# A change to a kernel

A Trainium2 kernel in Tile. Each change is traced through the code before it is run; then its result is given, and at the end why.

## The inputs

From the reference program:

~~~python
D_MODEL = 1024
BATCH = 1
SEQ = 256
DEPTH = 1
RET_HEADS = 4
RET_DK = 128
RET_DV = 256
RET_CHUNK = 128
ROPE_BASE = 10000.0
ATT_PATTERNS = ((128, 1), (512, 4), (2048, 16))
ATT_GROUPS = 3
ATT_HEADS_PER_GROUP = 4
ATT_HEADS = ATT_GROUPS * ATT_HEADS_PER_GROUP
ATT_DH = 128
ATT_QBLOCK = 128
REL_BUCKETS = 32
REL_MAX_EXACT = REL_BUCKETS // 2
REL_MAX_DIST = 2048
N_EXPERTS = 32
TOP_K = 4
D_EXPERT = D_MODEL
SWIGLU_LIMIT = 7.0
SWIGLU_ALPHA = 1.702
MOE_BLOCK = 128
EPS = 1e-6
GN_EPS = 1e-5
RET_QK_W = RET_HEADS * RET_DK
RET_V_W = RET_HEADS * RET_DV
ATT_W = ATT_HEADS * ATT_DH
ATT_OUT_W = ATT_HEADS_PER_GROUP * ATT_DH
IN_SPLITS = (RET_QK_W, RET_QK_W, RET_V_W, RET_V_W, ATT_W, ATT_W, ATT_W, D_MODEL, D_MODEL)
IN_W = 9728
DEPTH_2 = 2
N_MIXERS = 2
HEAD_DIM = 64
N_MIX_HEADS = 12
W_MIX = N_MIX_HEADS * HEAD_DIM
N_MEM_HEADS = 4
W_MEM = N_MEM_HEADS * HEAD_DIM
N_MEM = 256
GMLP_CHUNK = 128
MOBA_BLOCK = 256
MOBA_TOPK = 3
MOBA_Q_BLOCK = 64
LN_EPS = 1e-5
def setup_inputs(seed=0):
    out = dict(first_inputs(seed))
    for name, value in second_inputs(seed + 1).items():
        if name != "x":
            out[name + "_2"] = value
    return out
def setup_inputs(seed=0):
    import zlib
    import numpy as np
    out = dict(_drawn_inputs(seed))
    spreads = {}
    factors = {'g_mix': 4.208,
     'rel_bias': 5.609,
     'g_ffn': 3.565,
     'b_router': 5.51,
     'b_mlp1': 8.0,
     'b_mlp2': 45.157,
     'g_final': 2.715,
     'a_ln_v_g_2': 89.906,
     'a_ln_v_b_2': 91.574,
     'a_b_s_2': 8.948,
     'mem_2': 2.758,
     'w_mem_kv_2': 2.694}
    for name, (base, spread) in spreads.items():
        noise = np.random.default_rng([zlib.crc32(name.encode()), seed]).standard_normal(out[name].shape)
        drawn = base * np.exp(spread * noise) if base else spread * noise
        out[name] = __import__('jax').numpy.asarray(drawn.astype(out[name].dtype))
    for name, factor in factors.items():
        out[name] = (out[name] * factor).astype(out[name].dtype)
    return out
~~~

## The kernel

This version passes the check below. Parts that the changes do not touch are left out, as marked.

~~~python
import math
from contextlib import ExitStack, contextmanager
import numpy as np
import concourse.bass as bass
import concourse.tile as tile
from concourse import mybir
F32 = mybir.dt.float32
F32R = mybir.dt.float32r
I32 = mybir.dt.int32
U32 = mybir.dt.uint32
AF = mybir.ActivationFunctionType
OP = mybir.AluOpType
AX = mybir.AxisListType
PSUM = bass.MemoryType.PSUM
P = 128
T = 256
D = 1024
NEG = -1e30
RMS_EPS = 1e-6
NORM_EPS = 1e-5
ALPHA = 4.0 ** 0.25
DFF = 2816
SLOTS = 64
def _bucket(dist):
    small = dist < 16
    ratio = np.log(np.maximum(dist, 1).astype(np.float32) / np.float32(16)) / np.float32(math.log(128.0))
    large = np.minimum(16 + (ratio * np.float32(16)).astype(np.int32), 31)
    return np.where(small, dist, large)
def constants():
# ... lines 30 to 35 left out
    c["slots"] = np.tile(np.arange(64) + 1, (P, 2))
    c["experts"] = np.tile(np.arange(32), (P, 1))
# ... lines 38 to 79 left out
    def __init__(self):
        self.halves = []
    def __getitem__(self, ix):
        n = self.halves[0].shape[1]
        return self.halves[ix[1] // n][(ix[0], ix[1] % n) + tuple(ix[2:])]
class Weights:
    def __init__(self, tc, raw, nraw):
        self.nc, self.raw, self.nraw = tc.nc, raw, nraw
        self.plan, self.tiles, self.split_tiles, self.loads = [], {}, {}, []
        self.loaded = self.done = self.taken = 0
        self.ahead = 0
        self.parts = None
        self.tc, self.base = tc, None
        self.behind = {}
        self.extra = {}
        self.direct = set()
    @contextmanager
    def urgent(self):
        assert self.base is None
        self.base = self.tc.cur_priority
        with self.tc.high_priority():
            yield
        self.base = None
    def add(self, key, ap, whole=False):
        self.plan.append((key, ap, whole))
    def load_to(self, n):
        first = n - self.nraw
        for i in sorted(self.extra):
            n += first <= i <= n
        while self.loaded < min(n, len(self.plan)):
            ap = self.plan[self.loaded][1]
            k, f = ap.shape[1], ap.shape[2]
            t = self.extra[self.loaded] if self.loaded in self.extra else self.raw.tile([P, 2048], F32, name="raw")
            v = t[:, :k * f].rearrange("p (k f) -> p k f", f=f)
            self.loads.append(self.nc.sync.dma_start(v, ap))
            self.tiles[self.loaded] = v
            self.loaded += 1
    def split_half(self, i, half):
        if i in self.direct:
            self.split_tiles[i] = self.tiles[i], None
            return
        with self.tc.high_priority(offset=0 if self.base is None else self.tc.cur_priority - self.base):
            self.split_now(i, half)
    def split_now(self, i, half):
# ... lines 124 to 126 left out
        hi = self.parts.tile([P, 1024], F32R, name="whi")[:, :k * f].rearrange("p (k f) -> p k f", f=f)
        lo = self.parts.tile([P, 1024], F32R, name="wlo")[:, :k * f].rearrange("p (k f) -> p k f", f=f)
        with ExitStack() as es:
            for o in self.behind.pop((i, half), ()):
                es.enter_context(self.tc.issue_after(o.ins))
            self.nc.scalar.activation(hi, w, AF.Copy)
            self.nc.vector.tensor_tensor(lo, w, hi.bitcast(F32), OP.subtract)
        for p, t in zip(self.split_tiles.setdefault(i, (Part(), Part())), (hi, lo)):
            p.halves.append(t)
    def split_to(self, n):
        i = self.taken
        while n > 0 and i < len(self.plan):
            if not self.plan[i][2]:
                for half in range(2):
                    if n > 0 and 2 * i + half >= self.done:
                        self.load_to(i + self.nraw)
                        self.split_half(i, half)
# ... lines 144 to 149 left out
    def next(self, key):
        assert self.plan[self.taken][0] == key, (self.plan[self.taken][0], key)
        self.taken += 1
        return self.taken - 1
    def take_whole(self, key):
        self.load_to(self.taken + self.nraw)
        return self.tiles.pop(self.next(key))
    def take(self, key):
        self.split_to(self.ahead)
        return self.split_tiles.pop(self.next(key))
def body(tc, A, out, offs, dbg):
    nc = tc.nc
    V, S, PE = nc.vector, nc.scalar, nc.tensor
    ctx = ExitStack()
    ps = ctx.enter_context(tc.tile_pool(name="ps", bufs=4, space=PSUM))
    keep = ctx.enter_context(tc.tile_pool(name="keep", bufs=1))
    raw = ctx.enter_context(tc.tile_pool(name="rawp", bufs=6))
    sm = ctx.enter_context(tc.tile_pool(name="small", bufs=2))
    scratch = ctx.enter_context(tc.tile_pool(name="scratch", bufs=1, space=bass.MemoryType.DRAM))
    def bank(tag):
        return ps.tile([P, 512], F32, name="bank_" + tag, tag=tag)
    W = Weights(tc, raw, 6)
    def kpf(ap, c0, w, k0=0, kn=8):
        return ap[k0 * P:(k0 + kn) * P, c0:c0 + w].rearrange("(k p) f -> p k f", p=P)
    def plan_nat(key, ap, c0, w=512, kt=8):
        for k0 in range(0, kt, 4):
            W.add((key, k0), kpf(ap, c0, w, k0, min(4, kt - k0)), key[0] == "ada")
    w_ada, w_in = A["w_ada"][0], A["w_in"][0]
    ada_late = []
    ada_late += [4, 5, 10, 11, 6, 7, 8, 9]
    stage = []
    def want(kind, *a):
        stage.append((kind,) + a)
        if kind == "nat":
            plan_nat(a[0], a[1], a[2], 512, a[3] if len(a) > 3 else 8)
        elif kind == "sq":
            W.add((a[0], 0), kpf(a[1], a[2], 256))
    def late_ada(n=1):
        for _ in range(n):
            if ada_late:
                j = ada_late.pop(0)
                plan_nat(("ada", j), w_ada, j * 512)
                stage.append(("ada", j))
    for n, js in ((0, (0, 2)), (4, (1, 3))):
        for j in js:
            plan_nat(("ada", j), w_ada, j * 512)
        for q, c0 in (("rq", 0), ("rk", 512)):
            W.add((q, n), kpf(w_in, c0, 512, n, 4))
    for n, c0 in (("rv0", 1024), ("rv1", 1536), ("rg0", 2048), ("rg1", 2560)):
        want("nat", n, w_in, c0)
    for hp in range(2):
        for g in range(3):
            for n, c0 in (("aq", 3072), ("ak", 4608), ("av", 6144)):
                want("sq", (n, g, hp), w_in, c0 + g * 512 + hp * 256)
            if hp == 0 and g:
                late_ada(2)
    for h in range(2):
        want("nat", f"ga{h}", w_in, 7680 + 512 * h)
        want("nat", f"wro{h}", A["w_ret_o"][0], 512 * h)
    late_ada(2)
    for h in range(2):
        want("nat", f"gb{h}", w_in, 8704 + 512 * h)
        want("nat", f"wao{h}", A["w_att_o"][0], 512 * h, 4)
        if h == 0:
# ... lines 214 to 217 left out
    def plan_mem(i, kv):
        for n in kv:
            W.add((("m" + n, i), 0), kpf(A["w_mem_kv_2"][i], 256 * (n == "v"), 256))
    w1, w2 = A["w_mlp1"][0], A["w_mlp2"][0]
    jobs = []
# ... lines 223 to 229 left out
    for kind, e, c in jobs:
        if kind == "c":
            plan_nat((kind, e, c), w1[e], c * 512)
        else:
            for k0 in (4 * c, 4 * c + 2):
                W.add(((kind, e, c), k0), kpf(w2[e], 0, D, k0, 2))
    a_in, b_in = A["a_w_in_2"][0], A["b_w_in_2"][0]
    plan_mem(0, "k")
    plan_nat("av0", a_in, 768)
    plan_mem(0, "v")
    W.add(("av1", 0), kpf(a_in, 1280, 256))
    W.add(("aqm", 0), kpf(a_in, 1536, 256))
    plan_mem(1, "kv")
    plan_nat("au0", a_in, 0)
    W.add(("au1", 0), kpf(a_in, 512, 256))
    ffn_jobs = [("f", 0)] + [j for q in range(1, 10) for j in (("f", q), ("o", q - 1))]
    ffn_jobs[-1:] = [("f", 10), ("o", 8), ("o", 9), ("o", 10)]
    def plan_rest(i):
        for k0 in (0, 4):
            for h in range(2):
                W.add((("mo", i, h), k0), kpf(A["w_mix_out_2"][i], h * 512, 512, k0, 4))
        for kind, j in ffn_jobs:
            if kind == "f":
                W.add((("fg", i, j), 0), kpf(A["w_ffn_in_2"][i], j * 256, 256))
                W.add((("fu", i, j), 0), kpf(A["w_ffn_in_2"][i], DFF + j * 256, 256))
            else:
                W.add((("fo", i, j), 0), kpf(A["w_ffn_out_2"][i], 0, D, 2 * j, 2))
    plan_rest(0)
    for n, j in (("bv", 0), ("bv", 1), ("bqm", 0), ("bq", 0), ("bk", 0), ("bq", 1), ("bk", 1), ("bv", 2), ("bq", 2), ("bk", 2)):
        key = n if n == "bqm" else (n, j)
        W.add((key, 0), kpf(b_in, ("bq", "bk", "bv", "bqm").index(n) * 768 + j * 256, 256))
    plan_rest(1)
    def copy_s(o, i, **kw):
        return S.activation(o, i, AF.Copy, **kw)
    def split(hi, lo, src):
        return copy_s(hi, src), V.tensor_tensor(lo, src, hi.bitcast(F32), OP.subtract)
    def gemm_nat(key, xh, xl, w=512, kt=8, last=False):
        pss = [bank("a") for _ in range(2)]
        n = {0: 0, 1: 0}
        tot = kt * 3
        def mm(tb, xx, wpart):
            PE.matmul(pss[tb][:, :w], xx, wpart, start=n[tb] == 0, stop=n[tb] == tot - 1)
            n[tb] += 1
        def one(tb, k0, hi, lo, ks):
            for k in ks:
                xs = slice(tb * P, tb * P + P)
                mm(tb, xh[:, k0 + k, xs], hi[:, k])
                mm(tb, xh[:, k0 + k, xs], lo[:, k])
                mm(tb, xl[:, k0 + k, xs], hi[:, k])
        if last:
            us = []
            for k0 in range(0, kt, 4):
                us.append((k0, W.take((key, k0))))
                W.ahead = 2
            for tb in range(2):
                for k0, (hi, lo) in us:
                    one(tb, k0, hi, lo, range(4))
        else:
            for k0 in range(0, kt, 4):
                hi, lo = W.take((key, k0))
                for ks in ((0, 1), (2, 3)):
                    for tb in range(2):
                        one(tb, k0, hi, lo, ks)
        return pss
    def gemm_t(key, xh, xl, tag="a"):
        hi, lo = W.take((key, 0))
        b = bank(tag)
        v = b.rearrange("p (a t) -> p a t", t=T)
        for m in range(2):
            ms = slice(m * P, m * P + P)
            for k in range(8):
                PE.matmul(v[:, m], hi[:, k, ms], xh[:, k], start=k == 0, stop=False)
                PE.matmul(v[:, m], hi[:, k, ms], xl[:, k], start=False, stop=False)
                PE.matmul(v[:, m], lo[:, k, ms], xh[:, k], start=False, stop=k == 7)
        return v
    def after(*ops):
        es_ = ExitStack()
        for o in ops:
            es_.enter_context(tc.issue_after(o.ins))
        return es_
    def rows_each(w, v, tb, xh, xl):
        hi, lo = w
        ts = slice(tb * P, tb * P + P)
        for k in range(8):
            PE.matmul(v[:, tb], xh[:, k, ts], hi[:, k], start=k == 0, stop=False)
            PE.matmul(v[:, tb], xh[:, k, ts], lo[:, k], start=False, stop=False)
            PE.matmul(v[:, tb], xl[:, k, ts], hi[:, k], start=False, stop=k == 7)
    def gemm_v(key, xh, xl):
        w = W.take((key, 0))
        v = bank("a").rearrange("p (a t) -> p a t", t=T)
        for tb in range(2):
            rows_each(w, v, tb, xh, xl)
        return v
    def rsqrt(x, scale, eps, n):
        z = sm.tile([P, 16], F32, name="rs_z")[:, :n]
        t = sm.tile([P, 16], F32, name="rs_t")[:, :n]
        y = sm.tile([P, 16], F32, name="rs_y", bufs=4)[:, :n]
        V.tensor_scalar(z, x, scale, eps, OP.mult, OP.add)
        V.tensor_scalar(y.bitcast(I32), z.bitcast(I32), -0.5, float(0x5F1FFFF9), OP.mult, OP.add)
        za = sm.tile([P, 2], F32, name="rs_za")
        for i, (a, b) in enumerate(((0.703952253, 1.68191411), (0.5 * (1 + 3.2e-7), 1.5 * (1 + 3.2e-7)))):
            if n == 1:
                V.tensor_scalar(za[:, i:i + 1], z, -a, None, OP.mult)
                V.scalar_tensor_tensor(t, y, za[:, i:i + 1], y, OP.mult, OP.mult)
            else:
                V.scalar_tensor_tensor(t, y, -a, y, OP.mult, OP.mult)
                V.tensor_tensor(t, t, z, OP.mult)
            V.scalar_tensor_tensor(y, t, b, y, OP.add, OP.mult)
        return y
    cm = keep.tile([P, A["c_main"].shape[1]], F32, name="cm")
    def con(n):
        o, w = offs[n]
        return cm[:, o:o + w]
    ident = con("ident")
    x = keep.tile([P, 2, D], F32, name="x")
    gtf = keep.tile([P, D], F32, name="gtf")
    b1w = keep.tile([P, D], F32, name="b1w", tag="kv0")
    b1r = keep.tile([P, D], F32R, name="b1r", tag="kv1")
    x_rows = A["x"][0].rearrange("(b p) d -> p b d", p=P)
    def dump(name, ap):
        if name in dbg:
            nc.sync.dma_start(dbg[name], ap)
    es = ExitStack()
    pa = ctx.enter_context(tc.tile_pool(name="pa", bufs=1))
    W.parts = ctx.enter_context(tc.tile_pool(name="parts", bufs=6))
    W.ahead = 2
    pda = es.enter_context(tc.tile_pool(name="pda", bufs=1))
    hh = pa.tile([P, 8, T], F32R, name="hh", tag="hh")
    hl = pa.tile([P, 8, T], F32R, name="hl", tag="hl")
    reth = pa.tile([P, 8, T], F32R, name="reth", tag="reth")
    retl = pa.tile([P, 8, T], F32R, name="retl", tag="retl")
    rows = pda.tile([32, P], F32, name="rows", tag="rows")
# ... lines 362 to 365 left out
    b12 = pda.tile([P, 512], F32, name="b12")
# ... lines 367 to 372 left out
    cols = pda.tile([P, 32], F32, name="cols")
    V.tensor_copy(cols, b[:, :32])
    cs = pda.tile([P, 8], F32, name="cs")
# ... lines 376 to 378 left out
    def ada_cols(j, on_pe):
        ev = pda.tile([P, 512], F32, name="ada_ev", bufs=2)
        b = bank("b")
        n = 0
        for k0 in (0, 4):
            w = W.take_whole((("ada", j), k0))
            for k in range(4):
                c = cs[:, k0 + k:k0 + k + 1]
                if k0 + k in on_pe:
                    for q in range(4):
                        PE.matmul(b[:, n * 4 + q:n * 4 + q + 1], w[:, k, q * P:(q + 1) * P], c, start=True, stop=True)
                    n += 1
                elif k0 + k == 0:
                    V.tensor_scalar(ev, w[:, k], c, None, OP.mult)
                else:
                    V.scalar_tensor_tensor(ev, w[:, k], c, ev, OP.mult, OP.add)
        for q in range(4):
            PE.matmul(b[:, n * 4 + q:n * 4 + q + 1], ev[:, q * P:(q + 1) * P], con("ones")[:, :1], start=True, stop=True)
        if not n:
            return b[:, :4]
        r = pda.tile([P, 4], F32, name="ada_r", bufs=2)
        V.reduce_sum(r, b[:, :n * 4 + 4].rearrange("p (n q) -> p q n", q=4), AX.X)
        return r
    def ada_bcast(j, dst):
        ev = pda.tile([P, 512], F32, name="ada_ev", bufs=2)
        V.tensor_scalar(ev, b12, ident[:, j:j + 1], None, OP.mult)
        for k0 in (0, 4):
            w = W.take_whole((("ada", j), k0))
            for k in range(4):
                V.scalar_tensor_tensor(ev, w[:, k], cs[:, k0 + k:k0 + k + 1], ev, OP.mult, OP.add)
        b = bank("b")
        PE.matmul(b, con("ones"), ev, start=True, stop=True)
        copy_s(dst[:, (j % 2) * 512:(j % 2) * 512 + 512], b)
    sh_c = pda.tile([P, 8], F32, name="sh_c")
    sc_c = pda.tile([P, 8], F32, name="sc_c")
    def ada_shift(k0, on_pe):
        ks = slice(k0, k0 + 4)
        V.tensor_tensor(sh_c[:, ks], ada_cols(k0 // 4, on_pe), b_sh[:, ks], OP.add)
    def ada_scale(k0, on_pe):
        ks = slice(k0, k0 + 4)
        V.tensor_tensor(sc_c[:, ks], ada_cols(2 + k0 // 4, on_pe), b_sc[:, ks], OP.add)
        V.tensor_tensor(sc_c[:, ks], sc_c[:, ks], gmix[:, ks], OP.mult)
    ada_shift(0, (3, 7))
    er = ExitStack()
    pr = er.enter_context(tc.tile_pool(name="pr", bufs=1, reuse_waits="tile"))
    rot = pr.tile([P, 2, 2, P], F32, name="rot")
    dec = pr.tile([P, 4, 3, P], F32, name="dec")
    flip = pda.tile([P, P], F32, name="flip", tag="rows")
    ssq = pda.tile([P, 2], F32, name="ssq")
    xn = pa.tile([P, 2, D], F32, name="xn", tag="reth")
    xnT = pa.tile([P, 8, T], F32, name="xnT", tag="retl")
    for tb in range(2):
        S.activation(xn[:, tb], x[:, tb], AF.Square, accum_out=ssq[:, tb:tb + 1])
    rstd = rsqrt(ssq, 1.0 / D, RMS_EPS, 2)
    for tb in range(2):
        S.activation(xn[:, tb], x[:, tb], AF.Copy, scale=rstd[:, tb:tb + 1])
    def transpose_to(src, tag, k0):
        b = bank(tag).rearrange("p (k t) -> p k t", t=T)
        for tb in range(2):
            for k in range(2):
                PE.transpose(b[:, k, tb * P:tb * P + P], src[:, tb, (k0 + k) * P:(k0 + k + 1) * P], ident)
        return b
    for k0 in range(0, 8, 2):
        b = transpose_to(xn, "b", k0)
        copy_s(xnT[:, k0:k0 + 2], b)
    banks = {n: [bank("a") for _ in range(2)] for n in ("rq", "rk")}
    hT = xn.rearrange("p b d -> p (b d)").rearrange("p (k t) -> p k t", t=T)
    for k0 in (0, 4):
        with tc.high_priority():
            if k0:
                ada_shift(k0, ())
            ada_scale(k0, () if k0 else (7,))
            for k in range(k0, k0 + 4):
                last_s = S.activation(hh[:, k], xnT[:, k], AF.Identity, scale=sc_c[:, k:k + 1], bias=sh_c[:, k:k + 1])
                V.tensor_scalar(hT[:, k], xnT[:, k], sc_c[:, k:k + 1], sh_c[:, k:k + 1], OP.mult, OP.add)
                if k % 2:
                    kk = slice(k - 1, k + 1)
                    last_v = V.tensor_tensor(hl[:, kk], hT[:, kk], hh[:, kk].bitcast(F32), OP.subtract)
        if k0:
            with tc.issue_after(W.loads[9].ins):
                nc.sync.dma_start(rot, A["c_rot"])
            with tc.issue_after(W.loads[-1].ins):
                nc.sync.dma_start(dec, A["c_dec"])
                nc.sync.dma_start(flip, A["c_flip"])
                nc.sync.dma_start(b12[:12], A["b_ada"][0].rearrange("(j f) -> j f", f=512))
                nc.sync.dma_start(cm[:, 2 * P:], A["c_main"][:, 2 * P:])
        for n in ("rq", "rk"):
            with ExitStack() as es_:
                es_.enter_context(tc.issue_after(last_v.ins))
                if n == "rk":
                    es_.enter_context(tc.issue_after(last_s.ins))
                hi, lo = W.take((n, k0))
            if n == "rk":
                W.ahead = 2 + 4 * (k0 // 4)
            for ks in ((0, 1), (2, 3)):
                for tb in range(2):
                    ts = slice(tb * P, tb * P + P)
                    for k in ks:
                        PE.matmul(banks[n][tb], hh[:, k0 + k, ts], hi[:, k], start=k0 + k == 0, stop=False)
                        PE.matmul(banks[n][tb], hl[:, k0 + k, ts], hi[:, k], start=False, stop=False)
                    for k in ks:
                        PE.matmul(banks[n][tb], hh[:, k0 + k, ts], lo[:, k], start=False, stop=k0 + k == 7)
    late = {}
    def ada_late_step(j):
        if j == 4:
            late["gta"] = pt.tile([P, D], F32, name="gta")
        if j == 6:
            late["ss"] = pa.tile([P, 2, D], F32, name="ss", tag="reth")
        ada_bcast(j, gtf if j >= 10 else late["gta"] if j < 6 else late["ss"][:, j // 2 - 3])
        if j >= 8 and j < 10:
            hs = slice(j % 2 * 512, j % 2 * 512 + 512)
            g = pt.tile([P, 512], F32, name="gff", tag="aqT" if j == 8 else "akT")
            nc.scalar.dma_start(g, A["g_ffn"][:, hs].to_broadcast([P, 512]))
            s2 = late["ss"][:, 1, hs]
            V.scalar_tensor_tensor(s2, s2, 1.0, g, OP.add, OP.mult)
    cb = pr.tile([35, 512], F32, name="cb", tag="rot_r")[:, :396]
    cb2 = pr.tile([35, 12], F32, name="cb2")
    nc.scalar.dma_start(cb, A["c_bias"])
# ... lines 497 to 500 left out
    fsb = pr.tile([12, 384], F32, name="fsb", tag="rsc", bufs=2)
    copy_s(fsb, fb[:12, :384])
    fdr = scratch.tile([12, 384], F32, name="fdr")
    nc.scalar.dma_start(fdr, fsb)
    qkT = {}
    for n in ("rq", "rk"):
        pss = banks[n]
        qkT[n] = pr.tile([P, 4, T], F32, name=n + "T")
        for tb in range(2):
            pv = pss[tb].rearrange("p (h a d) -> p h a d", h=4, a=2)
            r = pr.tile([P, 512], F32, name="rot_r", tag="rot_r")
            r2 = pr.tile([P, 512], F32, name="rot_r2", tag="rot_r2")
            r2v = r2.rearrange("p (h a d) -> p h a d", h=4, a=2)
            V.tensor_tensor(r.rearrange("p (h d) -> p h d", h=4), pss[tb].rearrange("p (h d) -> p h d", h=4),
                            rot[:, 0, tb][:, None, :].to_broadcast([P, 4, P]), OP.mult)
            for a in range(2):
                V.tensor_tensor(r2v[:, :, a], pv[:, :, 1 - a],
                                rot[:, 1, tb, a * 64:a * 64 + 64][:, None, :].to_broadcast([P, 4, 64]), OP.mult)
            V.tensor_tensor(r, r, r2, OP.add)
            b = bank("b")
            for h in range(4):
                PE.transpose(b[:, h * P:h * P + P], r[:, h * P:h * P + P], ident)
            copy_s(qkT[n][:, :, tb * P:tb * P + P], b.rearrange("p (h t) -> p h t", h=4))
    rv = pa.tile([P, 2, D], F32, name="rv", tag="x1")
    rg = pa.tile([P, 2, D], F32, name="rg", tag="x2")
    for h in range(2):
        pss = gemm_nat(f"rv{h}", hh, hl)
        for tb in range(2):
            copy_s(rv[:, tb, h * 512:h * 512 + 512], pss[tb])
    for h in range(2):
        pss = gemm_nat(f"rg{h}", hh, hl)
        for tb in range(2):
            S.activation(rg[:, tb, h * 512:h * 512 + 512], pss[tb], AF.Silu)
    def ret_heads(hp):
        scs = []
        for h in (2 * hp, 2 * hp + 1):
            b = bank("b")
            PE.matmul(b[:, :T], qkT["rk"][:, h, :P], qkT["rq"][:, h], start=True, stop=True)
            PE.matmul(b[:, T:T + P], qkT["rk"][:, h, P:], qkT["rq"][:, h, P:], start=True, stop=True)
            sc = pr.tile([P, 3, P], F32, name="rsc", tag="rsc", bufs=2)
            V.tensor_tensor(sc.rearrange("p a t -> p (a t)"), b[:, :384],
                            dec[:, h].rearrange("p a t -> p (a t)"), OP.mult)
            scs.append(sc)
        st = pr.tile([P, 4, 6], F32, name="rst", bufs=2)
        mv = pr.tile([P, 4, 2], F32, name="rmv", bufs=2)
        ys = []
        for tb in range(2):
            y = bank("b")
            for a in range(2):
                vs = slice((2 * hp + a) * 256, (2 * hp + a + 1) * 256)
                ya = y[:, a * 256:(a + 1) * 256]
                if tb == 0:
                    PE.matmul(ya, scs[a][:, 0], rv[:, 0, vs], start=True, stop=True)
                else:
                    PE.matmul(ya, scs[a][:, 1], rv[:, 0, vs], start=True, stop=False)
                    PE.matmul(ya, scs[a][:, 2], rv[:, 1, vs], start=False, stop=True)
                V.bn_stats(st[:, tb * 2 + a], ya)
                V.bn_aggr(mv[:, tb * 2 + a], st[:, tb * 2 + a])
            ys.append(y)
        rs = rsqrt(mv[:, :, 1], 1.0, NORM_EPS, 4)
        for tb in range(2):
            for a in range(2):
                i = tb * 2 + a
                vs = slice((2 * hp + a) * 256, (2 * hp + a + 1) * 256)
                V.tensor_scalar(rg[:, tb, vs], rg[:, tb, vs], rs[:, i:i + 1], None, OP.mult)
                V.scalar_tensor_tensor(rg[:, tb, vs], ys[tb][:, a * 256:(a + 1) * 256], mv[:, i, 0:1], rg[:, tb, vs],
# ... lines 567 to 570 left out
    for k0 in range(0, 8, 2):
# ... lines 572 to 575 left out
    pt = ea.enter_context(tc.tile_pool(name="pt", bufs=1, reuse_waits="tile"))
    M = {}
    att = pa.tile([P, 2, 4, T], F32R, name="att", tag="x2")
    atth, attl = att[:, 0], att[:, 1]
    def att_bias(hp):
        mm_ = pa.tile([P, 4, 2, T], F32, name="M", tag="x1")
        M[hp] = mm_[:, :3]
        mf = mm_[:, 3]
        for g in range(3):
            fap = fdr[g * 4 + 2 * hp:g * 4 + 2 * hp + 2]
            nc.scalar.dma_start(mf, bass.AP(tensor=fap.tensor, offset=fap.offset, ap=[[1, P], [384, 2], [1, T]]))
            b = bank("b").rearrange("p (g c) -> p g c", c=T)
            PE.matmul(b, flip, mf, start=True, stop=True)
            copy_s(M[hp][:, g], b)
    s0, s1, vt = {}, {}, {}
    def att_group(g, hp):
        if g == 0:
            att_bias(hp)
            vt[hp] = pt.tile([P, 3, 2, T], F32, name="avt", bufs=1)
            s_ = pt.tile([P, 2304], F32, name="s_", tag="s")
            s0[hp] = s_[:, :768].rearrange("p (a g k) -> p a g k", a=2, g=3)
            s1[hp] = s_[:, 768:].rearrange("p (a g k) -> p a g k", a=2, g=3)
        qT = pt.tile([P, 2, T], F32, name="aqT", bufs=1)
        kT = pt.tile([P, 2, T], F32, name="akT", bufs=1)
        v = gemm_t(("aq", g, hp), hh, hl)
        S.activation(qT, v, AF.Copy, scale=P ** -0.5)
        v = gemm_t(("ak", g, hp), hh, hl)
        copy_s(kT, v)
        for a in range(2):
# ... lines 605 to 608 left out
            V.tensor_tensor(s0[hp][:, a, g], b[:, T:T + P], M[hp][:, g, a, P:], OP.add)
        v = gemm_v(("av", g, hp), hh, hl)
        copy_s(vt[hp][:, g], v)
    def softmax(s):
        nm = sm.tile([P, 1], F32, name="nm", bufs=4)
        l = sm.tile([P, 1], F32, name="lsum", bufs=4)
        V.reduce_max(nm, s, AX.X, negate=True)
        S.activation(s, s, AF.Exp, bias=nm, accum_out=l)
        V.reciprocal(l, l)
        V.tensor_scalar(s, s, l, None, OP.mult)
    def att_softmax(hp):
        for a in range(2):
# ... lines 621 to 623 left out
            for g in range(3):
# ... lines 625 to 628 left out
                eT = pt.tile([P, 384], F32, name="eT", bufs=2)
# ... lines 630 to 635 left out
    def gate(n, h):
        pss = gemm_nat(f"{n}{h}", hh, hl)
        s = pt.tile([P, 2, 512], F32, name="sig", tag="sig")
        for tb in range(2):
            s_ = S.activation(s[:, tb], pss[tb], AF.Sigmoid)
        sig[n, h] = s
        return s_
    for st_ in stage:
# ... lines 644 to 648 left out
        if isinstance(n, tuple):
            if n[0] == "aq":
                att_group(n[1], n[2])
            if n[0] == "av" and n[1] == 2:
                att_softmax(n[2])
        elif n[:2] in ("ga", "gb"):
# ... lines 655 to 663 left out
        elif n[:3] == "wro":
            h = int(n[3])
            if h == 0:
                m1 = pt.tile([P, 2304], F32, name="m1", tag="s")[:, :2048].rearrange("p (b d) -> p b d", b=2)
            pss = gemm_nat(n, reth, retl)
            for tb in range(2):
                V.tensor_tensor(m1[:, tb, h * 512:h * 512 + 512], pss[tb], sig["ga", h][:, tb], OP.mult)
        elif n[:3] == "wao":
            h = int(n[3])
            pss = gemm_nat(n, atth, attl, kt=4)
            hs = slice(h * 512, h * 512 + 512)
            for tb in range(2):
                t = sig["gb", h][:, tb]
                V.tensor_tensor(t, pss[tb], t, OP.mult)
                V.tensor_tensor(m1[:, tb, hs], m1[:, tb, hs], t, OP.add)
        elif n[:2] == "wo":
            h = int(n[2])
            if h == 0:
                for k0 in range(0, 8, 2):
                    b = transpose_to(m1, "b", k0)
                    split(hh[:, k0:k0 + 2], hl[:, k0:k0 + 2], b)
                rt = pt.tile([P, 1536], F32, name="rt", tag="avt")
                h2 = pt.tile([P, 2304], F32, name="h2", tag="s")[:, :2048].rearrange("p (b d) -> p b d", b=2)
                ss2 = rt[:, :4].rearrange("p (b h) -> p b h", b=2)
            W.ahead = 6 - 2 * h
            pss = gemm_nat(n, hh, hl, last=h == 1)
            W.ahead = 6
            wo_t = pt.tile([P, 2, 512], F32, name="wo_t", tag="sig")
            hs = slice(h * 512, h * 512 + 512)
            with tc.high_priority():
                for tb in range(2):
# ... lines 695 to 704 left out
    W.direct = {first_b + i for i in (9,)}
    for i, tag in ((6, "x1"), (7, "x2")):
        W.extra[first_b + i] = pa.tile([P, 2048], F32, name="raw", tag=tag)
    W.load_to(first_b + 6)
    def small(p, *shape):
        n = int(np.prod(shape))
        v = rt[:p, rt_used[0]:rt_used[0] + n]
        rt_used[0] += n
        if len(shape) == 2:
            v = v.rearrange("p (a b) -> p a b", a=shape[0])
        if len(shape) == 3:
            v = v.rearrange("p (a b c) -> p a b c", a=shape[0], b=shape[1])
        return v
# ... lines 718 to 721 left out
    h2h = pa.tile([P, 2, D], F32R, name="h2h", tag="hh")
    h2l = pa.tile([P, 2, D], F32R, name="h2l", tag="hl")
    h2T = pa.tile([P, 8, T], F32, name="h2T", tag="retl")
# ... lines 725 to 733 left out
    with after(late["sq", 1]):
        S.activation(small(P, 1), ss2[:, 0, :1], AF.Exp)
    tss = [slice(0, P), slice(P, T)]
    copied = None
    for tb in range(2):
        rs = rsqrt(ss2[:, tb, 1:], 1.0 / D, ss2[:, tb, :1], 1)
        for h in range(2):
            hs = slice(h * 512, h * 512 + 512)
            scaled = V.scalar_tensor_tensor(h2[:, tb, hs], h2[:, tb, hs], rs, late["ss"][:, 0, hs], OP.mult, OP.add)
            b = bank("b").rearrange("p (k t) -> p k t", k=4)
            for k in range(4):
                PE.transpose(b[:, k], h2[:, tb, (4 * h + k) * P:(4 * h + k + 1) * P], ident)
            c_ = copy_s(h2T[:, 4 * h:4 * h + 4, tss[tb]], b)
            copied = copied if h else c_
        if tb:
            for t_, after_ in ((0, (late["sq", 1], scaled)), (1, (scaled, copied))):
# ... lines 750 to 756 left out
    for tb in range(2):
        Ls.append(bank("b")[:, :32])
        PE.transpose(Ls[tb], lts[:, tss[tb]], ident[:32, :32])
    for tb in range(2):
# ... lines 761 to 770 left out
    G = keep.tile([P, 2, 32], F32, name="G")
    R = keep.tile([P, 2, 32], F32, name="R")
# ... lines 773 to 781 left out
    for tb in range(2):
# ... lines 783 to 785 left out
    over = keep.tile([P, 2, 32], F32, name="over")
    ov_b = keep.tile([P, 8, 2], F32, name="ov_b")
    ov_g = keep.tile([P, 1, 31], F32, name="ov_g")
# ... lines 789 to 793 left out
    novi = keep.tile([1, 1], I32, name="novi")
# ... lines 795 to 798 left out
    for i, tag in ((8, "reth"), (9, "retl")):
        W.extra[first_b + i] = pa.tile([P, 2048], F32, name="raw", tag=tag)
    W.load_to(first_b + 6)
    GT = keep.tile([32, T], F32, name="GT")
    gb_ = bank("b")
    for tb in range(2):
# ... lines 805 to 809 left out
    pe = ee.enter_context(tc.tile_pool(name="pe", bufs=1, reuse_waits="tile"))
    ohs = {0: pe.tile([P, 2, 4, SLOTS], F32R, name="ohg")}
    b2 = pe.tile([P, D], F32, name="b2", tag="y")[:32]
    nc.sync.dma_start(b2, A["b_mlp2"][0])
    selb = {0: pe.tile([P, 2, 2, SLOTS], F32R, name="selb", bufs=2)}
    glu0 = pe.tile([P, 4, SLOTS], F32, name="glu")
    spread = {0: pe.tile([P, 2, 2, P], F32, name="spread")}
    lin0 = pe.tile([P, 4, SLOTS], F32, name="lin", bufs=2)
    us0 = pe.tile([P, 512], F32, name="us", tag="us", bufs=2)
    hg = {i: pe.tile([P, 2, 8, 2, SLOTS], F32R, name=f"hg{i}") for i in range(2)}
    first = {"us": us0, "glu": glu0, "lin": lin0}
    def tile_of(n, *shape):
        return first.pop(n) if n in first else pe.tile([P, *shape], F32, name=n, tag=n, bufs=1 if n == "glu" else 2)
    acc = pa.tile([P, 2, D], F32, name="acc", tag="reth")
    jh = con("halves")
    bsel = con("bsel").rearrange("p (e h q) -> p e h q", e=32, h=2)
    apk2 = pa.tile([P, 2, 8, 2, SLOTS], F32R, name="apk2", tag="retl")
    ys, apk, ebank = {}, {}, {}
    def gather(g, d):
        if d == 0:
            if g:
                ohs[g] = pe.tile([P, 2, 4, SLOTS], F32R, name="ohg")
# ... lines 832 to 834 left out
            for p_ in (2 * g, 2 * g + 1):
                if p_ not in hg:
                    pool, tag = (pa, "x1") if p_ % 3 == 2 else (pe, f"hg{p_ % 3}")
                    hg[p_] = pool.tile([P, 2, 8, 2, SLOTS], F32R, name=f"hg{p_ % 3}", tag=tag)
        b = bank("b").rearrange("p (a e s) -> p a e s", a=2, e=4)
# ... lines 840 to 842 left out
        for pr_ in range(2):
            copy_s(hg[2 * g + pr_][:, :, d].rearrange("p e a s -> p a e s"), b[:, :, 2 * pr_:2 * pr_ + 2])
        return None if d else o_
    with tc.high_priority():
        for d in range(8):
# ... lines 848 to 850 left out
    W.behind = {(W.taken, h): (late["sq", 0], onehot) for h in range(2)}
# ... lines 852 to 854 left out
    def spread_pair(p_):
        od = pe.tile([P, 2, 2, P], F32, name="od", tag="us", bufs=2)
        b = bank("b").rearrange("p (e b t) -> p e b t", e=2, b=2)
        for i in range(2):
            for tb in range(2):
                e = 2 * p_ + i
                V.tensor_scalar(od[:, i, tb], con("slots"), R[:, tb, e:e + 1], G[:, tb, e:e + 1], OP.is_equal,
                                OP.mult)
                PE.transpose(b[:, i, tb], od[:, i, tb], ident)
        if p_ not in spread:
            spread[p_] = pe.tile([P, 2, 2, P], F32, name="spread")
        copy_s(spread[p_], b)
    def chunk(e, c):
        if c == 0:
            if e not in selb:
                selb[e] = pe.tile([P, 2, 2, SLOTS], F32R, name="selb", bufs=2)
            copy_s(selb[e], bsel[:, e, :, :, None].to_broadcast([P, 2, 2, SLOTS]))
        u = bank("a")
        for k0 in (0, 4):
            hi, lo = W.take((("c", e, c), k0))
            for k in range(4):
                st = hg[e // 2][:, e % 2, k0 + k]
                if lo is None:
                    PE.matmul(u, st.bitcast(F32), hi[:, k], start=k0 + k == 0, stop=False)
                    continue
                PE.matmul(u, st, hi[:, k], start=k0 + k == 0, stop=False)
                PE.matmul(u, st, lo[:, k], start=False, stop=False)
        PE.matmul(u, selb[e][:, c // 2], b1r[:, c % 2 * 512:c % 2 * 512 + 512], start=False, stop=True)
        us = tile_of("us", 512)
# ... lines 884 to 899 left out
        k0 = c // 2 * 4
# ... lines 901 to 903 left out
    def second(e, part):
        if part == 0:
            yb[e] = [bank("a") for _ in range(2)]
        for k0 in (4 * part, 4 * part + 2):
            if e == 31 and part:
                W.ahead = 8 - k0
            with after(*(low[e] if e == 31 and k0 else [])):
                hi, lo = W.take((("h", e, part), k0))
            for k in range(2):
                st = apk[e][:, k0 + k]
                for h in range(2):
                    hs = slice(h * 512, h * 512 + 512)
                    PE.matmul(yb[e][h], st, hi[:, k, hs], start=k0 + k == 0, stop=False)
                    PE.matmul(yb[e][h], st, lo[:, k, hs], start=False, stop=k0 + k == 7)
        if part == 0:
            return
        if e % 2 == 0:
            both = pa.tile([P, 2, D], F32, name="y", tag="x2")
            ys[e], ys[e + 1] = both[:, 0], both[:, 1]
        for h in range(2):
            hs = slice(h * 512, h * 512 + 512)
            if e < 28:
                copy_s(ys[e][:, hs], yb[e][h])
            else:
                y_ = V.tensor_tensor(ys[e][:, hs], yb[e][h], gtf[:, hs], OP.mult)
        if e == 31:
# ... lines 930 to 933 left out
        for tb in range(2):
            for q in range(2):
                qs = slice(q * 512, q * 512 + 512)
                b = bank("b")
                if e == 1:
                    PE.matmul(b, GT[:, tb * P:tb * P + P], b2[:, qs], start=True, stop=False)
                for i in range(2):
                    PE.matmul(b, spread[e // 2][:, i, tb], ys[e - 1 + i][:, qs], start=i == 0 and e > 1, stop=i == 1)
                if e == 1:
                    v_ = copy_s(acc[:, tb, qs], b)
                else:
                    to = acc if e < 28 else x
                    v_ = V.tensor_tensor(to[:, tb, qs], b, to[:, tb, qs], OP.add)
        return v_
    def past_slots():
        big = pe.tile([P, 2, 8, P], F32, name="ov_t", tag="hg1")
        h2T, aT = big[:, 0], big[:, 1]
        wt = pe.tile([P, D], F32, name="ov_w", tag="y")
        gl = pe.tile([P, P], F32, name="ov_glu", tag="glu")
        li = pe.tile([P, P], F32, name="ov_lin", tag="lin", bufs=2)
# ... lines 954 to 958 left out
        with tc.If(flag > 0):
            for tb in range(2):
                for k0 in (0, 4):
                    b = bank("b").rearrange("p (k t) -> p k t", t=P)
                    for k in range(4):
                        ks = slice((k0 + k) * P, (k0 + k + 1) * P)
                        PE.matmul(b[:, k], h2h[:, tb, ks].bitcast(F32), ident, start=True, stop=False)
                        PE.matmul(b[:, k], h2l[:, tb, ks].bitcast(F32), ident, start=False, stop=True)
                    copy_s(h2T[:, k0:k0 + 4], b)
                with tc.For_i(0, 32, 1) as e:
# ... lines 969 to 986 left out
                    for h in range(2):
                        hs = slice(h * 512, h * 512 + 512)
                        yo = bank("b")
                        for k0 in range(0, 8, 2):
# ... lines 991 to 997 left out
    def mem_load():
        mem_parts.append(pe.tile([P, 2, D], F32, name="mem", tag="hg1"))
        nc.sync.dma_start(mem_parts[0], A["mem_2"][0].rearrange("(b p) d -> p b d", p=P))
    def mem_t():
        mh = pa.tile([P, 8, T], F32R, name="mem_h", tag="hh")
        ml = pa.tile([P, 8, T], F32R, name="mem_l", tag="hl")
        for k0 in range(0, 8, 2):
            b = transpose_to(mem_parts[0], "b", k0)
            split(mh[:, k0:k0 + 2], ml[:, k0:k0 + 2], b)
        mem_parts[:] = [mh, ml]
    def mem_k(i):
        copy_s(kmT[i], gemm_t(("mk", i), *mem_parts))
    def mem_v(i):
        copy_s(vm[i], gemm_v(("mv", i), *mem_parts))
# ... lines 1012 to 1018 left out
    for kind, e, c in jobs:
# ... lines 1020 to 1024 left out
        if (kind, e, c) in ahead:
            gather(*ahead[kind, e, c])
        with W.urgent() if e == 31 and (kind, c) not in (("c", 0), ("c", 1)) else ExitStack():
            if kind == "c":
                if c == 3 and e % 2 == 0:
                    spread_pair(e // 2)
                chunk(e, c)
            else:
                last_x = second(e, c)
        if (kind, e, c) == ("c", 31, 3):
            last = [n for n, p_ in enumerate(W.plan) if p_[0][0] == ("h", 31, 1)][-1]
            gfin = pa.tile([P, 2048], F32, name="gfin", tag="x1")[:, :D]
# ... lines 1037 to 1041 left out
    def transposed(tb):
        if tb == 0:
            xT["h"] = pa.tile([P, 8, T], F32R, name="xh", tag="reth")
            xT["l"] = pa.tile([P, 8, T], F32R, name="xl", tag="retl")
        ts = slice(tb * P, tb * P + P)
        for k0 in (0, 4):
            b = bank("b").rearrange("p (k t) -> p k t", k=4)
            for k in range(4):
                PE.transpose(b[:, k], x[:, tb, (k0 + k) * P:(k0 + k + 1) * P], ident)
            s_ = copy_s(xT["h"][:, k0:k0 + 4, ts], b)
            v_ = V.tensor_tensor(xT["l"][:, k0:k0 + 4, ts], b, xT["h"][:, k0:k0 + 4, ts].bitcast(F32), OP.subtract)
        return v_, s_
    mem_t()
    kmT, vm = [], []
    for n, to in (("kmT", kmT), ("vm", vm)):
        t = keep.tile([P, 2, 2, T], F32, name=n, tag=f"kv{len(kmT) // 2}")
        to += [t[:, i] for i in range(2)]
    W.ahead = 2
    mem_k(0)
    base = tc.cur_priority
    with tc.high_priority():
        ss3 = sm.tile([P, 2], F32, name="ss3")
        v_ = None
        for tb in range(2):
            sq = pe.tile([P, D], F32, name="sq", tag="y")
            sq_ = S.activation(sq, x[:, tb], AF.Square, accum_out=ss3[:, tb:tb + 1])
        for tb in range(2):
            with after(*([v_] if tb else [])):
                rs = rsqrt(ss3[:, tb:tb + 1], 1.0 / D, RMS_EPS, 1)
                v_ = V.scalar_tensor_tensor(x[:, tb], x[:, tb], rs, gfin, OP.mult, OP.mult)
            t_ = transposed(tb)
            with tc.high_priority(offset=tc.cur_priority - base):
                if tb == 0:
# ... lines 1075 to 1078 left out
                    low_ = t_
                else:
                    with after(v_, low_[1]):
                        W.split_to(4)
    W.ahead = 6
# ... lines 1084 to 1086 left out
    pc = ec.enter_context(tc.tile_pool(name="pc", bufs=1, reuse_waits="tile"))
    em = ExitStack()
    pm = em.enter_context(tc.tile_pool(name="pm0", bufs=1, reuse_waits="tile"))
    def params(g, b, w=D):
        t = pa.tile([P, 2, D], F32, name="lnp", tag="x2")[:, :, :w]
        nc.scalar.dma_start(t[:, 0], g.to_broadcast([P, w]))
        if b is not None:
            nc.scalar.dma_start(t[:, 1], b.to_broadcast([P, w]))
        return t
    ws = pm.tile([P, 12, P], F32, name="ws")
    nc.scalar.dma_start(ws, A["a_w_s_2"][0].rearrange("g t s -> t g s"))
    tri = pc.tile([P, 2, P], F32, name="tri")
    nc.scalar.dma_start(tri, A["c_tri"].rearrange("p (a b) -> p a b", a=2))
    bsr = pm.tile([12, P], F32, name="bsr", tag="gu")
    nc.scalar.dma_start(bsr, A["a_b_s_2"][0])
    bs = pm.tile([P, 12], F32, name="bs")
# ... lines 1103 to 1110 left out
    qz = pa.tile([P, 2, 4, T], F32, name="qz", tag="x1")
# ... lines 1112 to 1114 left out
    junk = pc.tile([P, D], mybir.dt.bfloat16, name="junk")
    def normalize(dst, src, st, n, gb):
        mv = sm.tile([P, 2], F32, name="ln_mv", bufs=2)
        V.bn_aggr(mv, st[:, :n])
        rs = rsqrt(mv[:, 1:2], 1.0, NORM_EPS, 1)
        V.scalar_tensor_tensor(dst, src, mv[:, 0:1], gb[:, 0], OP.subtract, OP.mult)
        V.scalar_tensor_tensor(dst, dst, rs, gb[:, 1], OP.mult, OP.add)
    def add_norm(pss, gb, tb, pool, out_rows=None):
        st = sm.tile([P, 4], F32, name="ln_st", bufs=2)
        xt = x[:, tb]
        for h in range(2):
            hs = slice(h * 512, h * 512 + 512)
            V.scalar_tensor_tensor(xt[:, hs], xt[:, hs], ALPHA, pss[h], OP.mult, OP.add, accum_out=st[:, h:h + 1])
        V.tensor_scalar(st[:, 2:3], st[:, 0:1], st[:, 1:2], -1.0 / D, OP.add, OP.mult)
        S.activation(junk, xt, AF.Square, bias=st[:, 2:3], accum_out=st[:, 3:4])
        ln_y = pool.tile([P, 1536], F32, name="ln_y", tag=f"ex{tb}")[:, :D]
        V.scalar_tensor_tensor(ln_y, xt, st[:, 2:3], gb[:, 0], OP.add, OP.mult)
        rs = rsqrt(st[:, 3:4], 1.0 / D, NORM_EPS, 1)
        for h in range(2):
            hs = slice(h * 512, h * 512 + 512)
            v_ = V.scalar_tensor_tensor(xt[:, hs], ln_y[:, hs], rs, gb[:, 1, hs], OP.mult, OP.add)
            if out_rows is not None:
# ... lines 1137 to 1147 left out
        for tb in range(2):
# ... lines 1149 to 1152 left out
        for tb in range(2):
# ... lines 1154 to 1156 left out
    def heads_in(qt, v):
        for h in range(4):
            r_ = slice(h % 2 * 64, h % 2 * 64 + 64)
            S.activation(qt[r_, h], v[r_, h // 2], AF.Copy, scale=0.125)
    def pair_mem(pm, i, pair, qt, mh, ml):
        et = pm.tile([P, 1536], F32, name="exps", tag=f"ex{pair}")
        ex = et[:, :1024].rearrange("p (b a t) -> p b a t", b=2, a=2)
        with tc.high_priority():
            for tb in range(2):
# ... lines 1166 to 1168 left out
                nm = sm.tile([P, 2], F32, name="nm2", bufs=4)
                l = sm.tile([P, 2], F32, name="l2", bufs=4)
# ... lines 1171 to 1191 left out
    def pair_moba(pm, j, pair, qt, kt, vt_, mh, ml):
        causal2 = tri[:, 1:].to_broadcast([P, 2, P])
        et = pm.tile([P, 1536], F32, name="exps", tag=f"ex{pair}")
        ex = et[:, :1024].rearrange("p (b a t) -> p b a t", b=2, a=2)
        with tc.high_priority():
# ... lines 1197 to 1203 left out
            nm = sm.tile([P, 4], F32, name="nm4", bufs=4)
            l = sm.tile([P, 4], F32, name="l4", bufs=4)
# ... lines 1206 to 1229 left out
    def mix_out(i, mh, ml):
        pss = [[bank("a") for _ in range(2)] for _ in range(2)]
        def some(tb, h, w, k0, ks):
            ts = slice(tb * P, tb * P + P)
            for k in ks:
                PE.matmul(pss[tb][h], mh[:, k0 + k, ts], w[0][:, k], start=k0 + k == 0, stop=False)
                PE.matmul(pss[tb][h], mh[:, k0 + k, ts], w[1][:, k], start=False, stop=False)
                PE.matmul(pss[tb][h], ml[:, k0 + k, ts], w[0][:, k], start=False, stop=k0 + k == 7)
# ... lines 1238 to 1246 left out
        for tb in range(2):
# ... lines 1248 to 1250 left out
    def mix_tiles():
        return [pa.tile([P, 8, T], F32R, name="mix" + n, tag="h" + n) for n in "hl"]
    def gmlp():
        gb = params(A["a_ln_v_g_2"], A["a_ln_v_b_2"], 768)
        v = pm.tile([P, 1536], F32, name="gv").rearrange("p (b d) -> p b d", b=2)
        u = pm.tile([P, 2, 768], F32, name="gu", tag="gu")
        st = pc.tile([P, 2, 2, 6], F32, name="gst")
        pss = gemm_nat("av0", xT["h"], xT["l"])
        for tb in range(2):
# ... lines 1260 to 1263 left out
        for tb in range(2):
# ... lines 1265 to 1274 left out
        def gated(g0s):
            for g0 in g0s:
                b = bank("b").rearrange("p (g c d) -> p g c d", g=4, c=2)
                for g in range(4):
                    gs = slice((g0 + g) * 64, (g0 + g + 1) * 64)
                    PE.matmul(b[:, g], ws[:, g0 + g], v[:, :, gs], start=True, stop=True)
                    V.scalar_tensor_tensor(u[:, :, gs], b[:, g], bs[:, g0 + g:g0 + g + 1], u[:, :, gs], OP.add, OP.mult)
                k0 = g0 // 2
                b = transpose_to(u, "b", k0)
                split(mh[:, k0:k0 + 2], ml[:, k0:k0 + 2], b)
        pss = gemm_nat("au0", xT["h"], xT["l"])
        for tb in range(2):
# ... lines 1287 to 1293 left out
    def ffn(pf, i, gu):
# ... lines 1295 to 1297 left out
        for kind, j in ffn_jobs:
            if kind == "f":
                g = gu[0] if j == 0 else gemm_t(("fg", i, j), xT["h"], xT["l"], "b")
                sg = pf.tile([P, 2, T], F32, name="sg", bufs=2)
# ... lines 1302 to 1306 left out
                ah = pf.tile([P, 2, T], F32R, name="ah", bufs=3)
                al = pf.tile([P, 2, T], F32R, name="al", bufs=3)
# ... lines 1309 to 1329 left out
    for i in range(2):
        if i == 0:
            mh, ml = gmlp()
        else:
            mh, ml = mix_tiles()
            pm = em.enter_context(tc.tile_pool(name="pm1", bufs=1, reuse_waits="tile"))
            vts = []
            for j in range(3):
                vts.append(pm.tile([P, 2, T], F32, name="bvt", bufs=3))
# ... lines 1339 to 1343 left out
            for j in range(3):
# ... lines 1345 to 1348 left out
                kt = pm.tile([P, 2, T], F32, name="bkT", bufs=2)
# ... lines 1350 to 1363 left out
        pf = ef.enter_context(tc.tile_pool(name="pf", bufs=1, reuse_waits="tile"))
# ... lines 1365 to 1375 left out
NAMES = ("x", "c", "w_ada", "b_ada", "g_mix", "w_in", "rel_bias", "w_ret_o", "w_att_o", "w_o", "g_ffn", "w_router",
# ... lines 1377 to 1379 left out
def kernel(**inputs):
# ... lines 1381 to 1386 left out
    aps = {n[3:]: nc.dram_tensor(n, a.shape, mybir.dt.from_np(a.dtype), kind="ExternalInput").ap()
           for n, a in arrays.items()}
    out = nc.dram_tensor("out_0", (1, T, D), F32, kind="ExternalOutput").ap()
# ... lines 1390 to 1394 left out
~~~

## The check

Each version is built for the chip and then run in the instruction-level simulator with its race detector on. The run must end, and the outputs must be finite and agree with the reference within bounds. A version can fail by a data race, a semaphore race, a deadlock, NaN or inf, wrong values, a read of memory that it has not written, or a refusal by the build. The simulator fills memory that was never written with NaN and refuses most reads of bytes that still belong to an earlier tile. Tile gives a tile its slot at its first write; tiles of one tag take their slots in the order in which the code first writes them, while other ready work may be reordered; a deadlock over slots is found when the kernel is built.

## Change 1, to the kernel above

~~~diff
--- before.py
+++ after.py
@@ -190,12 +190,18 @@
                 j = ada_late.pop(0)
                 plan_nat(("ada", j), w_ada, j * 512)
                 stage.append(("ada", j))
+    early = 3
     for n, js in ((0, (0, 2)), (4, (1, 3))):
         for j in js:
+            if early == j:
+                W.add(("rv0", 0), kpf(w_in, 1024, 512, 0, 4))
             plan_nat(("ada", j), w_ada, j * 512)
+        if n and early == 4:
+            W.add(("rv0", 0), kpf(w_in, 1024, 512, 0, 4))
         for q, c0 in (("rq", 0), ("rk", 512)):
             W.add((q, n), kpf(w_in, c0, 512, n, 4))
-    for n, c0 in (("rv0", 1024), ("rv1", 1536), ("rg0", 2048), ("rg1", 2560)):
+    W.add(("rv0", 4), kpf(w_in, 1024, 512, 4, 4))
+    for n, c0 in (("rv1", 1536), ("rg0", 2048), ("rg1", 2560)):
         want("nat", n, w_in, c0)
     for hp in range(2):
         for g in range(3):
@@ -418,7 +424,7 @@
         ks = slice(k0, k0 + 4)
         V.tensor_tensor(sc_c[:, ks], ada_cols(2 + k0 // 4, on_pe), b_sc[:, ks], OP.add)
         V.tensor_tensor(sc_c[:, ks], sc_c[:, ks], gmix[:, ks], OP.mult)
-    ada_shift(0, (3, 7))
+    ada_shift(0, ())
     er = ExitStack()
     pr = er.enter_context(tc.tile_pool(name="pr", bufs=1, reuse_waits="tile"))
     rot = pr.tile([P, 2, 2, P], F32, name="rot")
@@ -443,11 +449,29 @@
         copy_s(xnT[:, k0:k0 + 2], b)
     banks = {n: [bank("a") for _ in range(2)] for n in ("rq", "rk")}
     hT = xn.rearrange("p b d -> p (b d)").rearrange("p (k t) -> p k t", t=T)
+    early_w = {}
+    def rv0_mm(k0):
+        if k0 == 0:
+            banks["rv0"] = [bank("b") for _ in range(2)]
+            hi, lo = early_w[0]
+        else:
+            hi, lo = W.take(("rv0", k0))
+        for ks in ((0, 1), (2, 3)):
+            for tb in range(2):
+                ts = slice(tb * P, tb * P + P)
+                for k in ks:
+                    PE.matmul(banks["rv0"][tb], hh[:, k0 + k, ts], hi[:, k], start=k0 + k == 0, stop=False)
+                    PE.matmul(banks["rv0"][tb], hl[:, k0 + k, ts], hi[:, k], start=False, stop=False)
+                    PE.matmul(banks["rv0"][tb], hh[:, k0 + k, ts], lo[:, k], start=False, stop=k0 + k == 7)
     for k0 in (0, 4):
         with tc.high_priority():
             if k0:
-                ada_shift(k0, ())
-            ada_scale(k0, () if k0 else (7,))
+                if early == 1:
+                    early_w[0] = W.take(("rv0", 0))
+                ada_shift(k0, (3, 7))
+                if early == 3:
+                    early_w[0] = W.take(("rv0", 0))
+            ada_scale(k0, (3, 6, 7) if k0 else (0,))
             for k in range(k0, k0 + 4):
                 last_s = S.activation(hh[:, k], xnT[:, k], AF.Identity, scale=sc_c[:, k:k + 1], bias=sh_c[:, k:k + 1])
                 V.tensor_scalar(hT[:, k], xnT[:, k], sc_c[:, k:k + 1], sh_c[:, k:k + 1], OP.mult, OP.add)
@@ -462,6 +486,10 @@
                 nc.sync.dma_start(flip, A["c_flip"])
                 nc.sync.dma_start(b12[:12], A["b_ada"][0].rearrange("(j f) -> j f", f=512))
                 nc.sync.dma_start(cm[:, 2 * P:], A["c_main"][:, 2 * P:])
+        if k0:
+            if early == 4:
+                early_w[0] = W.take(("rv0", 0))
+            rv0_mm(0)
         for n in ("rq", "rk"):
             with ExitStack() as es_:
                 es_.enter_context(tc.issue_after(last_v.ins))
@@ -478,6 +506,7 @@
                         PE.matmul(banks[n][tb], hl[:, k0 + k, ts], hi[:, k], start=False, stop=False)
                     for k in ks:
                         PE.matmul(banks[n][tb], hh[:, k0 + k, ts], lo[:, k], start=False, stop=k0 + k == 7)
+    rv0_mm(4)
     late = {}
     def ada_late_step(j):
         if j == 4:
@@ -524,7 +553,7 @@
     rv = pa.tile([P, 2, D], F32, name="rv", tag="x1")
     rg = pa.tile([P, 2, D], F32, name="rg", tag="x2")
     for h in range(2):
-        pss = gemm_nat(f"rv{h}", hh, hl)
+        pss = gemm_nat(f"rv{h}", hh, hl) if h else banks["rv0"]
         for tb in range(2):
             copy_s(rv[:, tb, h * 512:h * 512 + 512], pss[tb])
     for h in range(2):
~~~

### Trace

**1. The diff, hunk by hunk.**
- Plan: `early = 3`. `("rv0", 0)` moves in front of `("ada", 3)`, `("rv0", 4)` is added after the rq/rk entries, and rv0 leaves `stage`. This touches plan indices, raw slots (6) and the order of the loads.
- `ada_shift(0, (3, 7))` becomes `ada_shift(0, ())`. This touches `ada_ev`, `ada_r` and one "b" bank.
- `early_w` and `rv0_mm` are new: two "b" banks, and the `whi`/`wlo` parts (6 slots each).
- In the k0 loop, the shift for k0=4 takes `(3, 7)`, rv0,0 is taken after it, and the scale takes `(3, 6, 7) if k0 else (0,)`.
- `rv0_mm(0)` runs before rq/rk of k0=4, and `rv0_mm(4)` after the loop.
- The rv loop uses `banks["rv0"]` for h=0.

**2. Plan order against take order.** By hand, the plan is: ada0 0,1; ada2 2,3; rq0 4; rk0 5; ada1 6,7; rv0,0 at 8; ada3 9,10; rq4 11; rk4 12; rv0,4 at 13; rv1 14,15. The takes are: `ada_shift(0)` 0,1; `ada_scale(0)` 2,3; rq 4; rk 5; `ada_shift(4)` 6,7; `W.take(("rv0", 0))` 8; `ada_scale(4)` 9,10; rq 11; rk 12; `rv0_mm(4)` 13; `gemm_nat("rv1")` 14. Every `assert self.plan[self.taken][0] == key` holds. From index 14 on the plan is as before, so later indices do not shift.

**3. Does `W.loads[9]` still exist where it is used?** It was ada3's second half and is now its first. By the k0=4 scale, loads go beyond index 14, so the index is valid. It only adds an order on the sync queue for `rot`. Closed.

**4. Raw slots.** Taking 8 calls `load_to(14)`, so load 13 is issued into the slot of tile 7, whose readers are ada1's k 4 to 7, already emitted. The same take then loads 14 into the slot of 8, whose readers are the splits of both halves, emitted by `W.take`. No load needs a release that lies behind it.

**5. Parts slots.** Could the held rv0 halves block later splits? `W.ahead` is 2 when 8 is taken, giving 2 of 6 `whi` slots. rq4 takes 2 and rk4 takes 2, so six are held. `W.ahead` then becomes 6, and `rv0_mm(4)` splits 13, 14 and 15. The first of these wait for the matmuls of `rv0_mm(0)`, which need only hh, hl and split 8 and stand earlier in PE order. Part of `split_to` is left out; the printed lines show no cycle.

**6. PSUM banks.** `ps` has bufs=4 with tags a and b, so 8 banks. rq and rk hold four "a". rv0 takes two "b", leaving two for `fb` and the four rotary transposes. If one of those comes to an rv0 slot, the release is `copy_s(rv[:, tb, ...], pss[tb])`, which needs only finished matmuls and the first write of `rv` (tag x1), not those transposes. No cycle is visible. rv1 takes "a" banks after rq/rk are read, as rv0 did.

**7. Accumulation in rv0.** `start=k0 + k == 0` is met once per bank, at k=0 of `rv0_mm(0)`; `stop` is met at k=7 on the lo product, the last of that bank. The Trainium skill's page on PSUM says a `first_mm` clears only its own 2 KiB bank, and rv0[0], rv0[1], rq and rk lie in different banks. The groups may stay open side by side. All three products per k are present, as in `gemm_nat`. Operands are hh/hl and the parts in SBUF, F32R both sides. Legal.

**8. `ada_shift(0, ())`.** In `ada_cols(0, ())`, k=0 goes to `elif k0 + k == 0`, and `V.tensor_scalar(ev, w[:, k], c, None, OP.mult)` writes all 512 columns of ev. k=1 to 7 accumulate. n stays 0, and `b[:, :4]` is returned. Four columns, all written. Good.

**9. `ada_scale(0, (0,))`.** This calls `ada_cols(2 + 0, (0,))`. A fresh `ev = pda.tile([P, 512], F32, name="ada_ev", bufs=2)` is made. Who writes it first?
- k0=0, k=0: `if k0 + k in on_pe` is true. Four matmuls go to b[:, 0:4], and n=1. ev is not touched.
- The `elif k0 + k == 0` branch is skipped, as it belongs to the same if-chain.
- k0=0, k=1: 1 is not in `(0,)` and is not 0, so the else runs: `V.scalar_tensor_tensor(ev, w[:, k], c, ev, OP.mult, OP.add)`. It has ev as an input and as its output.
- k=2 to 7 go the same way.

Does anything else initialise ev? The only initialiser in `ada_cols` is the `tensor_scalar` at index 0. `ada_cols` itself is not changed by the diff. The old sets were `(3, 7)`, `(7,)` and `()`, none with 0, so the branch was always reached. Here it is never reached for j=2.

**10. Which bytes does k=1 read?** `ada_ev` has two slots. The tile of `ada_shift(0, ())` uses one; this tile is the second of that tag, and no earlier `ada_ev` tile has written the other slot. `ada_bcast` uses the name only later. Either the slot has never been written and holds the simulator's NaN, or its bytes belong to an earlier tile and the read is refused. Followed onward, ev goes through the four `con("ones")` matmuls into b[:, 4:8], then `reduce_sum` into r, `sc_c`, hh and hl, and everything after.

**11. The other on_pe sets.** `ada_shift(4, (3, 7))` is `ada_cols(1, (3, 7))`: index 0 initialises ev, n reaches 2, and 12 columns are written and reduced. `ada_scale(4, (3, 6, 7))` is `ada_cols(3, ...)`: index 0 initialises, n=3, 16 columns. Both fit a bank and are fully written. Only `(0,)` is at fault.

**12. The stage loop.** rv0 is no longer in `stage`. The start of that loop is left out; the printed branches name aq, av, ga, gb, wro, wao and wo, none of them rv0. Nothing printed needs the entry.

**13. Weighing.** Plan order, raw slots, parts, banks and accumulation flags close. The unwritten `ev` at index 1 of `ada_cols(2, (0,))` is certain on every schedule and comes near the start of the kernel, before any output. NaN in later values would only be its consequence; the first fault met is a vector instruction reading memory that nothing wrote. The forecast is a read of unwritten memory.

Verdict before the run: it reads memory that it has not written, or goes out of bounds (chance of passing: 2 in 100).

### Result

The version read memory that it had not written, or went out of bounds.

~~~text
RuntimeError: Attempt to read data for sbuf tensor ada_ev_186 (id: 38) accessed memory that's uninitialized
~~~

## Trying a fix

Steps 9 and 10 found this fault: `ada_ev_186` is the `ev` of `ada_cols(2, (0,))`, first touched by the accumulating k=1 instruction. The repair starts `ev` at the lowest index outside `on_pe`. `ada_cols` is the place, since that keeps the set `(0,)` as chosen.

~~~diff
--- before.py
+++ after.py
@@ -395,5 +395,5 @@
                         PE.matmul(b[:, n * 4 + q:n * 4 + q + 1], w[:, k, q * P:(q + 1) * P], c, start=True, stop=True)
                     n += 1
-                elif k0 + k == 0:
+                elif k0 + k == min(set(range(8)) - set(on_pe)):
                     V.tensor_scalar(ev, w[:, k], c, None, OP.mult)
                 else:
~~~

For `(0,)` the initialising `tensor_scalar` now falls on index 1 and writes all 512 columns before index 2 accumulates; the matmuls of index 0 keep b[:, 0:4], and the sum covers all eight terms. The sets without 0 still start at index 0. No tile or count is added. What remains is a fault hidden behind the first, such as a slot deadlock over the two rv0 banks or the parts; the printed lines show none, so a pass is likely. Chance of passing: 87 in 100.

The patched version passed the check.

The pass confirms the patch as a cure: `ev` starts at the lowest index outside `on_pe`, for any set that leaves an index out. The whole change stays, `(0,)` included; no order is added and nothing is given up. The pass also shows no second fault behind the first, which the forecast had left open. The patched version was not run on a chip. No other printed place shows the same slip.

## Why change 1 failed

The rule that decides is the check's own: a vector instruction's read of memory that was never written is refused. That the branch is skipped comes from the code. The helper `ada_cols` stood unchanged in the passing kernel, protected there because no set given to it contained 0, so index 0 always started `ev`.

A chip would be harmed (not run): the code adds seven products onto whatever the slot holds, and the sum feeds `sc_c`, `hh` and `hl`.

The trace in hindsight. The forecast before the first run was right. Step 9 decided it, by running the if-chain of `ada_cols(2, (0,))` to index 1; step 10 traced the slot and left two ways open, never written or another tile's bytes, of which the message settles the first. The failing version was built and reached the simulator, so the asserts of step 2 held and no deadlock over slots was found, which bears out steps 4, 5 and 6 on that point. That run stopped too early to test the values of step 7. The patched version keeps the plan, the banks and the matmuls of `rv0_mm` as the change made them, so its pass bears out step 7, and step 11 on the other sets. Steps 5 and 12 leaned on partly left-out code, `split_to` and the head of the stage loop; the pass shows no fault there.

To carry over. When a change takes an index out of an accumulation loop, check that something still writes the accumulator, without reading it, before the first index that adds to it.
